# Hybrid transformer layer with gated recurrence, short convolutions, pooling and feed-forward

A Trainium2 kernel in Tile, and a series of changes to it. Each change is traced through the code, then its result is given.

The kernel projects a normalised activation through weight blocks, runs convolution, recurrence and pooling branches, mixes them, and finishes with a feed-forward stage, an embedding gate and norms. Operands are split into `hi` and `lo` F32R parts, and `products` sums three matmuls per term in PSUM banks from `psA` (three slots) and `psB` (five slots). Python generators driven by `Flow`, an estimated clock, decide the order in which instructions are emitted, and `tc.manual_schedule()` keeps that order on each engine queue. `Event` objects order producers before consumers, while `Slots` objects such as `mm_slots` and `pre_slots` delay the emission of a tile's first write until earlier tiles of its tag have had their last reads emitted. Tile adds the semaphores and gives a tile its slot at its first write.

## The inputs

The reference program's inputs, by name, type and shape:

~~~text
x: float32 [1, 1024, 1024]
p: float32 [1, 1, 1024, 256]
norm1_g: float32 [1, 1024]
w_in: float32 [1, 1024, 3080]
conv_qkv: float32 [1, 4, 1536]
a_log: float32 [1, 4]
dt_bias: float32 [1, 4]
onorm_g: float32 [1, 128]
pool_w: float32 [1, 4, 64, 64]
pool_scale: float32 [1, 256]
sconv_w: float32 [1, 3, 256]
w_out: float32 [1, 1024, 1024]
norm2_g: float32 [1, 1024]
w_gate: float32 [1, 1024, 2816]
w_up: float32 [1, 1024, 2816]
w_down: float32 [1, 2816, 1024]
ple_proj: float32 [1, 256, 1024]
ple_gate: float32 [1, 1024, 1024]
final_g: float32 [1024]
~~~

## The kernel

This version passes the check below. Parts that the changes do not touch are left out, as marked.

~~~python
import heapq
from contextlib import ExitStack
import concourse.bass as bass
import concourse.tile as tile
from concourse import mybir
from concourse.masks import make_identity
from concourse._compat import with_exitstack
F32 = mybir.dt.float32
F32R = mybir.dt.float32r
AF = mybir.ActivationFunctionType
ALU = mybir.AluOpType
PSUM = bass.MemoryType.PSUM
DRAM = bass.MemoryType.DRAM
P = 128
S = 1024
HALF = 512
D = 1024
KT = 8
NH = 4
NT = 8
NFF = 22
EPS = 1e-6
V_N1, V_N2, V_FG, V_TAP, V_STAP, V_PS, V_ON = 0, 8, 16, 24, 72, 78, 80
V_IWIN, V_ICNT, V_ALOG, V_DT = 81, 83, 115, 119
NV = 123
T_R, T_F, T_T, T_32, T_64 = 0.216, 0.223, 0.115, 0.045, 0.1
class Flow:
    def __init__(self):
        self.now, self.seq, self.due, self.free, self.chain = 0.0, 0, [], {}, 0.0
    def left(self):
        return max(0.0, self.chain - self.now) + 0.15
    def lag(self, name):
        return max(0.0, self.free.get(name, 0.0) - self.now) + 0.05
    def pe(self, cost):
        self.now += cost
        self.chain = max(self.chain, self.now)
    def take(self, slots):
        for ev in slots.take():
            self.until(ev)
    def spawn(self, gen, delay=0.0):
        self.seq += 1
        heapq.heappush(self.due, (self.now + delay, self.seq, gen))
    def step(self):
# ... lines 44 to 56 left out
        else:
            self.spawn(gen, max(delay, ev.at + delay - self.now if ev is not None else 0.0))
    def tick(self, cost):
        self.now = self.chain = self.now + cost
        while self.due and self.due[0][0] <= self.now:
            self.step()
    def until(self, *events):
        while not all(e.done for e in events):
            self.now = max(self.now, self.due[0][0])
            self.step()
class Engine:
    def __init__(self, flow, engine, name):
        self.flow, self.engine, self.name = flow, engine, name
    def cost(self, op, a, kw):
        out = kw.get("out", a[0] if a else None)
        n = 1
        for d in out.shape[1:]:
            n *= d
        if self.name == "act":
            return 0.08 + 0.00083 * n + 0.1 * sum(not isinstance(kw.get(k, 0.0), float) for k in ("scale", "bias")) \
                + 0.1 * ("accum_out" in kw)
        if self.name == "pool":
            return 0.25 + (0.142 if kw.get("op") == ALU.pow else 0.001) * n
        fast = op in ("tensor_scalar", "tensor_copy") and "in_" not in kw
        return 0.07 + n * (0.0083 if op == "reciprocal" else 0.00052 if fast or op == "memset" else 0.00104)
    def __getattr__(self, op):
        f = getattr(self.engine, op)
        if op == "dma_start":
            return f
        def call(*a, **kw):
            fl = self.flow
            fl.chain = max(fl.free.get(self.name, 0.0), fl.now, fl.chain) + self.cost(op, a, kw)
            fl.free[self.name] = fl.chain
            return f(*a, **kw)
        return call
class Event:
    def __init__(self, flow, count=1):
        self.flow, self.count, self.done, self.at, self.waiting = flow, count, False, 0.0, []
    def set(self, delay=0.0):
        self.count -= 1
        self.at = max(self.at, self.flow.now + delay)
        if self.count == 0:
            self.done = True
            for gen, d in self.waiting:
                self.flow.spawn(gen, self.at - self.flow.now + d)
class Slots:
    def __init__(self, flow, n):
        self.flow, self.n, self.queue = flow, n, []
    def take(self):
        if self.n == 0:
            self.queue.append(Event(self.flow))
            yield self.queue[-1]
        else:
            self.n -= 1
    def after(self, n):
        left = [n]
        def used():
            left[0] -= 1
            if left[0] == 0:
                self.give()
        return used
    def give(self):
        if self.queue:
            self.queue.pop(0).set()
        else:
            self.n += 1
@with_exitstack
def kernel_body(
    ctx: ExitStack,
    tc: tile.TileContext,
# ... lines 127 to 139 left out
):
    nc = tc.nc
    pe, sync = nc.tensor, nc.sync
    ctx.enter_context(tc.manual_schedule())
    fl = Flow()
    vec, act, pool = Engine(fl, nc.vector, "vec"), Engine(fl, nc.scalar, "act"), Engine(fl, nc.gpsimd, "pool")
    const = ctx.enter_context(tc.tile_pool(name="const", bufs=1))
    stg = ctx.enter_context(tc.tile_pool(name="stg", bufs=2))
    psA = ctx.enter_context(tc.tile_pool(name="psA", bufs=3, space=PSUM))
    psB = ctx.enter_context(tc.tile_pool(name="psB", bufs=5, space=PSUM))
    scr = ctx.enter_context(tc.tile_pool(name="scr", bufs=1, space=DRAM))
    gen = ctx.enter_context(tc.tile_pool(name="gen", bufs=49))
    ldx = ctx.enter_context(tc.tile_pool(name="ldx", bufs=1))
    uid = [0]
    def nm(s):
        uid[0] += 1
        return f"{s}_{uid[0]}"
    def unit(dtype=F32, shape=(P, HALF)):
        return gen.tile(list(shape), dtype, tag="u", name=nm("u"))
    def load(src, tag, pool_, shape=(P, HALF)):
        t = pool_.tile(list(shape), F32, tag=tag, name=nm(tag))
        sync.dma_start(out=t, in_=src)
        return t
    mm_slots, held = Slots(fl, 3), set()
    def bank(small=False):
        if small:
            return psB.tile([P, HALF], F32, tag="dn", name=nm("dn"))
        fl.take(mm_slots)
        ps = psA.tile([P, HALF], F32, tag="mm", name=nm("mm"))
        held.add(id(ps))
        return ps
    def free(ps):
        if id(ps) in held:
            held.remove(id(ps))
            mm_slots.give()
    def bc(col, n):
        return col.unsqueeze(2).broadcast_to([col.shape[0], col.shape[1], n])
    def q4(ap):
        return ap.rearrange("p (t c) -> p t c", c=P)
    def half(hf):
        return slice(hf * HALF, (hf + 1) * HALF)
    vt = const.tile([P, NV], F32, name="vt")
    ident = const.tile([P, P], F32, name="ident")
    make_identity(nc, ident)
    ones = const.tile([P, P], F32, name="ones")
    pool.memset(ones, 1.0)
    triu = const.tile([P, P], F32, name="triu")
    pool.affine_select(out=triu, in_=ones, pattern=[[1, P]], compare_op=ALU.is_ge,
                       fill=0.0, base=0, channel_multiplier=-1)
    mhalf = const.tile([P, 8], F32, name="mhalf")
    pool.memset(mhalf, -0.5)
    def split(raw, hi, lo):
        act.copy(out=hi, in_=raw)
        vec.tensor_tensor(out=lo, in0=raw, in1=hi.bitcast(F32), op=ALU.subtract)
    def split_unit(raw, u=unit):
        hi, lo = u(F32R), u(F32R)
        split(raw, hi, lo)
        return hi, lo
    def w_tiles(hp=None, th="wh", tl="wl"):
        hp = hp or stg
        return (hp.tile([P, KT, P], F32R, tag=th, name=nm(th)),
                hp.tile([P, KT, P], F32R, tag=tl, name=nm(tl)))
    class Weights:
        def __init__(self, srcs):
            self.srcs, self.raw, self.running, self.ready = list(srcs), [], [], []
        def fetch(self):
            if self.srcs and len(self.raw) < 2:
                src, kind = self.srcs.pop(0)
                raw = stg.tile([P, KT, P], F32, tag="wr", name=nm("wr"))
                sync.dma_start(out=raw, in_=src)
                self.raw.append((raw, kind))
        def split_next(self):
            raw, kind = self.raw.pop(0)
            hi, lo = w_tiles(*kind())
            for k in (slice(0, 4), slice(4, 8)):
                split(raw[:, k, :], hi[:, k, :], lo[:, k, :])
                yield fl.left()
            self.ready.append((hi, lo))
            self.fetch()
        def prepare(self, n=1):
            for _ in range(n):
                if self.raw:
                    self.running.append(self.split_next())
                    fl.spawn(self.running[-1])
        def next(self):
            while not self.ready:
                for _ in self.running.pop(0):
                    pass
            self.running = [g for g in self.running if g.gi_frame is not None]
            return self.ready.pop(0)
    def mm(out, lhsT, rhs, start, stop):
        pe.matmul(out=out, lhsT=lhsT, rhs=rhs, start=start, stop=stop)
    def products(out, terms, quantum=6):
        n, c = len(terms), 0
        for i, (wh, wl, ah, al) in enumerate(terms):
            for lhsT, rhs in ((wh, ah), (wh, al), (wl, ah)):
                mm(out, lhsT, rhs, i == 0 and lhsT is wh and rhs is ah, i == n - 1 and lhsT is wl)
                c += 1
                if c % quantum == 0 or c == 3 * n:
                    fl.tick(T_R * out.shape[-1] / HALF * (quantum if c % quantum == 0 else c % quantum))
    def gemm(w, acts, order=range(KT), small=False):
        ps = bank(small)
        products(ps, [(w[0][:, k, :], w[1][:, k, :]) + acts[k] for k in order])
        return ps
    ph1 = ctx.enter_context(ExitStack())
    one = ph1.enter_context(tc.tile_pool(name="one", bufs=1))
    pre = ph1.enter_context(tc.tile_pool(name="pre", bufs=3))
    ldz = ph1.enter_context(tc.tile_pool(name="ldz", bufs=4))
    kq_slots, ldw_slots, pre_slots = Slots(fl, 9), Slots(fl, 3), Slots(fl, 3)
    def big(dtype=F32):
        return one.tile([P, S], dtype, tag="kq", bufs=9, name=nm("kq"))
    def load_wt(src):
        t = one.tile(list(src.shape), F32, tag="ldw", bufs=3, name=nm("ldw"))
        sync.dma_start(out=t, in_=src)
        return t
    def small(shape, name):
        return one.tile(list(shape), F32, name=name)
    N0 = 3
    w0 = [w_tiles(), w_tiles(), tuple(big(F32R).rearrange("p (k c) -> p k c", c=P) for _ in range(2))]
    raw0 = [stg.tile([P, KT, P], F32, tag="wr", name=nm("wr")) for _ in range(2)]
# ... lines 260 to 263 left out
    def x_load():
        if len(xq) < 16:
            k, hf = divmod(len(xq), 2)
            x = unit()
            sync.dma_start(out=x, in_=xT[k, :, half(hf)])
            xq.append(x)
    def w0_load(b, r):
        sync.dma_start(out=raw0[b][:, r], in_=w_in[first[b], :, r])
# ... lines 272 to 289 left out
    sync.dma_start(out=abr, in_=w_ab)
    hT = [[None] * KT, [None] * KT]
    ssq1 = [None, None]
    x_ev = [[Event(fl) for _ in range(2)] for _ in range(KT)]
    x_done = [Event(fl, KT), Event(fl, KT)]
    w0_ev = [[Event(fl), Event(fl)] for _ in range(N0)]
    def w0_split(b, r, ev):
        split(raw0[b][:, r], w0[b][0][:, r], w0[b][1][:, r])
        ev.set(fl.left())
    def x_proc():
        todo = {(0, 0): (0, ra, 0), (0, 1): (1, ra, 0), (1, 0): (2, ra, 0),
                (2, 0): (0, rb, 1), (2, 1): (1, rb, 1), (3, 0): (2, rb, 1)}
        for k in range(KT):
            for hf in range(2):
                if (k, hf) in todo:
                    b, r, e = todo[k, hf]
                    w0_split(b, r, w0_ev[b][e])
                x = xq[2 * k + hf]
                g = vt[:, V_N1 + k:V_N1 + k + 1]
                hi, lo = unit(F32R), unit(F32R)
                act.activation(out=hi, in_=x, func=AF.Copy, scale=g)
                vec.scalar_tensor_tensor(out=lo, in0=x, scalar=g, in1=hi.bitcast(F32),
                                         op0=ALU.mult, op1=ALU.subtract)
                hT[hf][k] = (hi, lo)
                x_ev[k][hf].set(fl.left())
                sq = unit()
                act.activation(out=sq, in_=x, func=AF.Square)
                if k == 0:
                    ssq1[hf] = sq
                else:
                    pool.tensor_tensor(out=ssq1[hf], in0=ssq1[hf], in1=sq, op=ALU.add)
                x_done[hf].set(fl.left())
                x_load()
                yield fl.lag("act")
        kq_slots.give()
    def rstd(ssq, n=4):
        ps = bank(True)
        for t in range(n):
            mm(ps[:, t:t + 1], ssq[:, t * P:(t + 1) * P], ones[:, 0:1], True, True)
        fl.pe(n * T_F)
        ms = const.tile([P, 4], F32, tag="ms", bufs=2, name=nm("ms"))
        vec.tensor_scalar(out=ms[:, 0:n], in0=ps[:, 0:n], scalar1=1.0 / D, scalar2=EPS,
                          op0=ALU.mult, op1=ALU.add)
        rs = const.tile([P, 4], F32, tag="rs", bufs=2, name=nm("rs"))
        pool.tensor_tensor(out=rs[:, 0:n], in0=ms[:, 0:n], in1=mhalf[:, 0:n], op=ALU.pow)
        yield fl.left()
        return rs
    def rows(rs, dg, n=4):
        for t in range(n):
            vec.tensor_scalar(out=dg[:, t * P:(t + 1) * P], in0=ident, scalar1=rs[:, t:t + 1],
                              scalar2=None, op0=ALU.mult)
        yield fl.left()
        ps = bank(True)
        mm(ps[:, 0:n * P], ones, dg[:, 0:n * P], True, True)
        fl.pe(n * T_R)
        return ps
    rstdB, rs1 = [None, None], [None, None]
    rs_done = [Event(fl), Event(fl)]
    rstd_done = [Event(fl), Event(fl)]
    def rstd1(hf):
        yield x_done[hf]
        rs1[hf] = yield from rstd(ssq1[hf])
        rs_done[hf].set(0.0)
        ps = yield from rows(rs1[hf], unit())
        rstdB[hf] = unit()
        act.copy(out=rstdB[hf], in_=ps)
        rstd_done[hf].set(fl.left())
    fl.spawn(x_proc(), 3.5)
    for hf in range(2):
        fl.spawn(rstd1(hf))
    beta, ekl, egl = (small([P, NT, NH], n) for n in ("beta", "ekl", "egl"))
    gce = small([P, 2, 32], "gce")
    gc = gce[:, 0, :].rearrange("p (t h) -> p t h", h=NH)
    egc = gce[:, 1, :].rearrange("p (t h) -> p t h", h=NH)
    gc_d = scr.tile([2, NT, NH, P], F32, name="gc_d")
    w_d = scr.tile([NH, 2, P, HALF], F32, name="w_d")
    gates_done = Event(fl)
    w_done = [Event(fl, 2) for _ in range(NH)]
    def gates(ps):
        yield rs_done[0]
        yield rs_done[1]
        abt = small([P, NT, 16], "abt")
        for hf in range(2):
            r = slice(4 * hf, 4 * hf + 4)
            vec.tensor_tensor(out=abt[:, r, :], in0=ps[:, 0:NT * 16].rearrange("p (t c) -> p t c", c=16)[:, r, :],
                              in1=bc(rs1[hf], 16), op=ALU.mult)
        def g32(name):
            return small([P, NT, NH], name)
        def rep(o):
            return vt[:, o:o + NH].unsqueeze(1).broadcast_to([P, NT, NH])
        ya, yb, un, den, s2, pol, gg = (g32(n) for n in ("ya", "yb", "un", "den", "s2", "pol", "gg"))
        vec.tensor_tensor(out=ya, in0=abt[:, :, 0:4], in1=abt[:, :, 8:12], op=ALU.add)
        vec.tensor_tensor(out=yb, in0=abt[:, :, 4:8], in1=abt[:, :, 12:16], op=ALU.add)
        vec.tensor_tensor(out=ya, in0=ya, in1=rep(V_DT), op=ALU.add)
        ea = small([P, NH], "ea")
        act.activation(out=ea, in_=vt[:, V_ALOG:V_ALOG + NH], func=AF.Exp)
        act.activation(out=un, in_=ya, func=AF.Abs)
        act.activation(out=un, in_=un, func=AF.Exp, scale=-1.0)
        act.activation(out=beta, in_=yb, func=AF.Exp, scale=-1.0)
        vec.tensor_scalar(out=den, in0=un, scalar1=2.0, scalar2=None, op0=ALU.add)
        vec.reciprocal(out=den, in_=den)
        vec.tensor_tensor(out=un, in0=un, in1=den, op=ALU.mult)
        vec.tensor_tensor(out=s2, in0=un, in1=un, op=ALU.mult)
        vec.tensor_scalar(out=pol, in0=s2, scalar1=1.0 / 17.0, scalar2=None, op0=ALU.mult)
        for n in (15, 13, 11, 9, 7, 5, 3):
            vec.scalar_tensor_tensor(out=pol, in0=pol, scalar=1.0 / n, in1=s2, op0=ALU.add, op1=ALU.mult)
        vec.scalar_tensor_tensor(out=pol, in0=pol, scalar=1.0, in1=un, op0=ALU.add, op1=ALU.mult)
        vec.tensor_scalar(out=ya, in0=ya, scalar1=0.0, scalar2=None, op0=ALU.max)
        vec.scalar_tensor_tensor(out=ya, in0=pol, scalar=2.0, in1=ya, op0=ALU.mult, op1=ALU.add)
        vec.scalar_tensor_tensor(out=gg, in0=ya, scalar=-1.0,
                                 in1=ea.unsqueeze(1).broadcast_to([P, NT, NH]),
                                 op0=ALU.mult, op1=ALU.mult)
        vec.tensor_scalar(out=beta, in0=beta, scalar1=1.0, scalar2=None, op0=ALU.add)
        vec.reciprocal(out=beta, in_=beta)
        yield fl.left()
# ... lines 405 to 411 left out
        vec.tensor_copy(out=gl, in_=ps[:, 32:64])
        act.activation(out=gce[:, 1, :], in_=gce[:, 0, :], func=AF.Exp)
        vec.tensor_tensor(out=ekl.rearrange("p t h -> p (t h)"), in0=gl, in1=gce[:, 0, :], op=ALU.subtract)
        act.activation(out=ekl, in_=ekl, func=AF.Exp)
        act.activation(out=egl.rearrange("p t h -> p (t h)"), in_=gl, func=AF.Exp)
        yield fl.left()
        ps = bank(True)
        pe.transpose(out=ps[0:64, 0:P], in_=gce.rearrange("p a c -> p (a c)"), identity=ident)
        fl.pe(T_T)
        gcT = small([64, P], "gcT")
        vec.tensor_copy(out=gcT, in_=ps[0:64, 0:P])
        sync.dma_start(out=gc_d.rearrange("a t h c -> (a t h) c"), in_=gcT)
        gates_done.set()
        ws = []
        todo = [(h, hf) for h in range(NH) for hf in range(2)]
        for h, hf in todo:
            w = unit(shape=(P, 4, P))
            sync.dma_start(out=w, in_=gc_d[0, hf * 4:hf * 4 + 4, h, :].partition_broadcast(P))
            ws.append(w)
        yield 4.5
        for (h, hf), w in zip(todo, ws):
            for t in range(4):
                vec.tensor_scalar(out=w[:, t, :], in0=w[:, t, :], scalar1=gc[:, hf * 4 + t, h:h + 1],
                                  scalar2=None, op0=ALU.subtract)
            act.activation(out=w, in_=w, func=AF.Abs)
            act.activation(out=w, in_=w, func=AF.Exp, scale=-1.0)
            act.dma_start(out=q4(w_d[h, hf]), in_=w)
            w_done[h].set(fl.left() + 2.6)
            yield fl.left()
    def conv_evac(tap, dst, ready):
        prev, used = [None], pre_slots.after(2)
        def evac(ps, hf):
            yield rstd_done[1]
            yield from pre_slots.take()
            t = pre.tile([P, HALF + 3], F32, tag="pre", name=nm("pre"))
            if hf == 0:
                pool.memset(t[:, 0:3], 0.0)
            else:
                act.copy(out=t[:, 0:3], in_=prev[0][:, HALF:HALF + 3])
                used()
            vec.tensor_tensor(out=t[:, 3:], in0=ps, in1=rstdB[hf], op=ALU.mult)
            free(ps)
            prev[0] = t
            a = dst(hf)
            act.activation(out=a, in_=q4(t[:, 0:HALF]), func=AF.Copy, scale=vt[:, tap:tap + 1])
            yield fl.left()
            for i in range(1, 4):
                vec.scalar_tensor_tensor(out=a, in0=q4(t[:, i:i + HALF]),
                                         scalar=vt[:, tap + i:tap + i + 1],
                                         in1=a, op0=ALU.mult, op1=ALU.add)
                yield fl.left()
            used() if hf == 0 else pre_slots.give()
            act.activation(out=a, in_=a, func=AF.Silu)
            ready[hf].set(fl.left())
        return evac
    def z_evac(h):
        def evac(ps, hf):
            t = unit()
            vec.tensor_tensor(out=t, in0=ps, in1=rstdB[hf], op=ALU.mult)
            free(ps)
            act.activation(out=t, in_=t, func=AF.Silu)
            act.dma_start(out=zs_d[h, hf], in_=t)
            z_done[h][hf].set(fl.left() + 2.6)
            yield 0
        return evac
    def events(*shape):
        if len(shape) == 1:
            return [Event(fl) for _ in range(shape[0])]
        return [events(*shape[1:]) for _ in range(shape[0])]
# ... lines 481 to 485 left out
    k_ev, q_ev, v_ev, l_ev, vb_ev, q2_ev, z_done = (events(NH, 2) for _ in range(7))
    ssk = small([P, NH, 2, NT], "ssk")
    bt2, cfr, cfv, osq, of = (small([P, NH, NT], n) for n in ("bt2", "cfr", "cfv", "osq", "of"))
    zs_d = scr.tile([NH, 2, P, HALF], F32, name="zs_d")
    U = small([P, 2, NT, P], "U")
    EA = small([64, 2, NT, 64], "EA")
# ... lines 492 to 494 left out
    ld_d = scr.tile([2, 2, NT, 4, 32, 32], F32, name="ld_d")
    td_d = scr.tile([2, 2, 2, NT, 4, 32, 16], F32, name="td_d")
    def sumsq(ps, h, s, hf):
        for t in range(4):
            jk = one.tile([P, P], F32, tag="jk", bufs=2, name=nm("jk"))
            act.activation(out=jk, in_=ps[:, t * P:(t + 1) * P], func=AF.Square,
                           accum_out=ssk[:, h, s, hf * 4 + t:hf * 4 + t + 1])
    def transposes(src):
        ps = bank(True)
        for t in range(4):
            pe.transpose(out=ps[:, t * P:(t + 1) * P], in_=src[:, t, :], identity=ident)
        fl.pe(4 * T_T)
        return ps
    def k_prep(h, hf):
# ... lines 509 to 516 left out
        rk = one.tile([P, 4], F32, tag="rk", bufs=3, name=nm("rk"))
# ... lines 518 to 543 left out
    def q_prep(h, hf):
        yield q_ev[h][hf]
        ps = transposes(kq[h][hf][:, :, 1, :])
        sumsq(ps, h, 1, hf)
        q2_ev[h][hf].set(fl.left())
    def v_prep(h, hf):
        yield v_ev[h][hf]
        yield l_ev[h][hf]
        ps = transposes(vv[h][hf])
        vb[h][hf] = unit(shape=(P, 4, P))
        vec.tensor_tensor(out=vb[h][hf], in0=q4(ps), in1=bc(cfv[:, h, hf * 4:hf * 4 + 4], P),
                          op=ALU.mult)
        vb_ev[h][hf].set(fl.left())
    u_ev = events(2)
    def pair_solve(pr):
# ... lines 559 to 586 left out
        E = unit(shape=(P, 2, NT, 32))
# ... lines 588 to 609 left out
        X = unit()
# ... lines 611 to 623 left out
        def c32(ap):
            return ap.rearrange("p (i t c) -> p i t c", i=2, c=32)
# ... lines 626 to 668 left out
    def pair_scan(pr, finish):
        St = [None, None]
        A = [[None, None], [None, None]]
# ... lines 672 to 681 left out
        for t in range(NT):
# ... lines 683 to 690 left out
            if t > 0:
# ... lines 692 to 695 left out
                for i, h in enumerate(hs):
                    r.append(one.tile([P, P], F32, tag="r", bufs=3, name=nm("r")))
# ... lines 698 to 706 left out
            vn = one.tile([P, 2, P], F32, tag="vn", bufs=2, name=nm("vn"))
# ... lines 708 to 711 left out
            if t < NT - 1:
# ... lines 713 to 715 left out
                for i, h in enumerate(hs):
                    sn = one.tile([P, P], F32, tag="st", bufs=4, name=nm("st"))
# ... lines 718 to 731 left out
            for i, h in enumerate(hs):
                jk = one.tile([P, P], F32, tag="jk", bufs=2, name=nm("jk"))
# ... lines 734 to 742 left out
    def o_finish(h, hf, finish):
# ... lines 744 to 747 left out
        m = one.tile([P, 4], F32, tag="om", bufs=4, name=nm("om"))
# ... lines 749 to 762 left out
    mx_d = scr.tile([KT, 2, P, HALF], F32, name="mx_d")
# ... lines 764 to 766 left out
    def to_dram(k, hf, t):
        pool.dma_start(out=mx_d[k, hf], in_=t)
        mx_ev[k][hf].set(fl.left() + 2.6)
        yield 0
    def to_mix(k, hf, t):
        yield in_done[hf]
        mix[hf][k] = split_unit(t)
        if k not in (2, 3, 7):
            ldw_slots.give()
        mix_done[hf].set(fl.left())
    def reload():
        for hf in range(2):
            yield in_done[hf]
            for k in (4, 5, 6, 0, 1):
                yield mx_ev[k][hf]
                yield from ldw_slots.take()
                t = load_wt(mx_d[k, hf])
                fl.spawn(to_mix(k, hf, t), 2.6)
                yield fl.left()
    def sconv_evacs(c, finish):
        bufc, prod, used = {}, {}, pre_slots.after(2)
        c_ev, h_ev = events(2), events(2)
        def use_c(ps, hf):
            t = unit()
            vec.tensor_tensor(out=t, in0=ps, in1=rstdB[hf], op=ALU.mult)
            free(ps)
            bufc[hf] = t
            yield 0
        def use_h(ps, hf):
            yield from pre_slots.take()
            t = pre.tile([P, HALF + 3], F32, tag="pre", name=nm("pre"))
            if hf == 0:
                pool.memset(t[:, 0:3], 0.0)
            else:
                act.copy(out=t[:, 0:3], in_=prod[0][0][:, HALF:HALF + 3])
                used()
            vec.tensor_tensor(out=t[:, 3:], in0=ps, in1=rstdB[hf], op=ALU.mult)
            free(ps)
            vec.tensor_tensor(out=t[:, 3:], in0=t[:, 3:], in1=bufc[hf], op=ALU.mult)
            a = bufc[hf]
            tap = V_STAP + c * 3
            act.activation(out=a, in_=t[:, 1:1 + HALF], func=AF.Copy, scale=vt[:, tap:tap + 1])
            prod[hf] = (t, a)
            yield fl.left()
            for i in range(1, 3):
                vec.scalar_tensor_tensor(out=a, in0=t[:, 1 + i:1 + i + HALF],
                                         scalar=vt[:, tap + i:tap + i + 1],
                                         in1=a, op0=ALU.mult, op1=ALU.add)
                yield fl.left()
            used() if hf == 0 else pre_slots.give()
            vec.tensor_tensor(out=a, in0=a, in1=rstdB[hf], op=ALU.mult)
        def use_b(ps, hf):
            a = prod[hf][1]
            vec.tensor_tensor(out=a, in0=ps, in1=a, op=ALU.mult)
            free(ps)
            yield from finish(6 + c, hf, a)
        return use_c, use_h, use_b
    pw_sb = small([P, 2, P], "pw_sb")
    pool.memset(pw_sb, 0.0)
    for g in range(4):
        r = slice(64 * (g % 2), 64 * (g % 2) + 64)
        sync.dma_start(out=pw_sb[r, g // 2, r], in_=pool_w[g])
    HB = 16
    def pool_evac(c):
        xs = [None]
        n_ev = Event(fl, 2)
        def evac(ps, hf):
            if hf == 0:
                xs[0] = big()
                fl.spawn(pool_rest(c, xs, n_ev))
            vec.tensor_tensor(out=xs[0][:, half(hf)], in0=ps, in1=rstdB[hf], op=ALU.mult)
            free(ps)
            n_ev.set(fl.left())
            yield 0
        return evac
    def pool_rest(c, xs, n_ev):
        yield n_ev
        xs = xs[0]
        yield from kq_slots.take()
        sa = big()
        lv = (2, 4) if c == 0 else (8, 16)
        vec.tensor_copy(out=sa[:, 0:1], in_=xs[:, 0:1])
        vec.tensor_tensor(out=sa[:, 1:], in0=xs[:, 1:], in1=xs[:, :S - 1], op=ALU.add)
        yield fl.left()
        sh = 2
        while sh < lv[1]:
            r = slice(0, P) if sh < lv[0] else slice(64, P)
            for a0, b0 in ((HALF, S), (sh, HALF)):
                tt = unit()
                vec.tensor_tensor(out=tt[r, 0:b0 - a0], in0=sa[r, a0:b0], in1=sa[r, a0 - sh:b0 - sh],
                                  op=ALU.add)
                vec.tensor_copy(out=sa[r, a0:b0], in_=tt[r, 0:b0 - a0])
                yield fl.left()
            sh *= 2
        first = one.tile([P, HB], F32, tag="plf", bufs=1, name=nm("plf"))
        vec.tensor_tensor(out=first, in0=sa[:, 0:HB], in1=vt[:, V_ICNT + c * HB:V_ICNT + (c + 1) * HB],
                          op=ALU.mult)
        vec.tensor_tensor(out=first, in0=first, in1=xs[:, 0:HB], op=ALU.subtract)
        vec.scalar_tensor_tensor(out=sa, in0=sa, scalar=vt[:, V_IWIN + c:V_IWIN + c + 1],
                                 in1=xs, op0=ALU.mult, op1=ALU.subtract)
        vec.tensor_copy(out=sa[:, 0:HB], in_=first)
        yield fl.left()
        for hf in range(2):
            ps = bank(True)
            mm(ps, pw_sb[:, c, :], sa[:, half(hf)], True, True)
            fl.pe(4 * T_R)
            t = unit()
            act.activation(out=t, in_=ps, func=AF.Copy, scale=vt[:, V_PS + c:V_PS + c + 1])
            yield from to_dram(4 + c, hf, t)
        kq_slots.give()
        kq_slots.give()
    def mk_dst(kind, h):
        def dst(hf):
            if kind == "v":
                vv[h][hf] = unit(shape=(P, 4, P))
                return vv[h][hf]
            if kind == "k":
                kq[h][hf] = big().rearrange("p (t a c) -> p t a c", a=2, c=P)
            return kq[h][hf][:, :, 0 if kind == "k" else 1, :]
        return dst
    PLE = ((0, 0, HALF), (1, 0, HALF // 2), (1, HALF // 2, HALF))
# ... lines 888 to 910 left out
    for h in range(NH):
        for hf in range(2):
            for f in (k_prep, q_prep, v_prep):
                fl.spawn(f(h, hf))
    for pr in range(2):
        fl.spawn(pair_solve(pr))
        fl.spawn(pair_scan(pr, to_mix if pr else to_dram))
    fl.spawn(reload())
    banks = [[bank(b == 2 or b + hf == 2) for hf in range(2)] for b in range(N0)]
    assert tuple(b for b, _, _ in blocks[:N0]) == first
    for k in range(KT):
        for b in range(N0):
            for hf in range(2):
                fl.until(x_ev[k][hf], w0_ev[b][k // 4])
                (wh, wl), (ah, al) = w0[b], hT[hf][k]
                mm(banks[b][hf], wh[:, k, :], ah, k == 0, False)
                mm(banks[b][hf], wh[:, k, :], al, False, False)
                mm(banks[b][hf], wl[:, k, :], ah, False, k == KT - 1)
                fl.tick(3 * T_R)
            if k == KT // 2 and b < 2:
                wts.fetch()
            if k == KT - 1 and b == 0:
                wts.prepare()
    for b in range(N0):
        for sl in blocks[b][2]:
            fl.take(sl)
        for hf in range(2):
            fl.spawn(blocks[b][1](banks[b][hf], hf), 0.1)
    abw = one.tile([P, KT, 16], F32R, name="abw")
    abz = one.tile([P, KT, 16], F32R, name="abz")
    pool.memset(abz.bitcast(F32), 0.0)
    act.copy(out=abw[:, :, 0:8], in_=abr)
    act.copy(out=abz[:, :, 0:8], in_=abr)
    vec.tensor_tensor(out=abw[:, :, 8:16], in0=abr, in1=abw[:, :, 0:8].bitcast(F32), op=ALU.subtract)
    ps = bank(True)
    for t in range(NT):
        for k in range(KT):
            for i, ab in enumerate((abw, abz)):
                mm(ps[:, t * 16:t * 16 + 16], hT[t // 4][k][i][:, (t % 4) * P:(t % 4 + 1) * P], ab[:, k, :],
                   k + i == 0, k + i == KT)
        fl.tick(16 * T_32)
    fl.spawn(gates(ps))
    kq_slots.give()
    kq_slots.give()
    for n, (blk, evac, slots) in enumerate(blocks[N0:]):
        for sl in slots:
            fl.take(sl)
        w = wts.next()
        for hf in range(2):
            ps = gemm(w, hT[hf])
            fl.spawn(evac(ps, hf), 0.3)
            if hf == 0:
                wts.prepare()
            if blk == blocks[-1][0]:
                in_done[hf].set(0.3)
    x1 = [[None] * KT, [None] * KT]
    h2 = [[None] * KT, [None] * KT]
# ... lines 968 to 970 left out
    h2_ev = [Event(fl, KT), Event(fl, KT)]
    xl_ = []
    def xl_load(n):
        if n < 2 * KT:
            xl_.append(load(xT[n % KT, :, half(n // KT)], "ldx", ldx))
    def out_evac(ps, j, hf):
        xl = xl_.pop(0)
        x = x1[hf][j] = unit()
        vec.tensor_tensor(out=x, in0=ps, in1=xl, op=ALU.add)
        free(ps)
        xl_load(hf * KT + j + 1)
        if j == 0:
            ssq2[hf] = unit()
            act.activation(out=ssq2[hf], in_=x, func=AF.Square)
        else:
            sq = unit()
            act.activation(out=sq, in_=x, func=AF.Square)
            yield fl.left()
            vec.tensor_tensor(out=ssq2[hf], in0=ssq2[hf], in1=sq, op=ALU.add)
        x1_ev[hf].set(fl.left())
    def norm2(hf):
        yield x1_ev[hf]
        rs = yield from rstd(ssq2[hf])
        ps = yield from rows(rs, unit())
        yield 0.3
        for j in range(KT):
            t = unit()
            vec.scalar_tensor_tensor(out=t, in0=x1[hf][j], scalar=vt[:, V_N2 + j:V_N2 + j + 1], in1=ps,
                                     op0=ALU.mult, op1=ALU.mult)
            h2[hf][j] = split_unit(t)
            h2_ev[hf].set(fl.left())
            yield fl.left()
    xl_load(0)
    for hf in range(2):
        fl.until(mix_done[hf])
        fl.spawn(norm2(hf))
        for j in range(KT):
            w = wts.next()
            wts.prepare()
            ps = gemm(w, mix[hf], order=korder)
            fl.spawn(out_evac(ps, j, hf), 0.3)
    ph1.close()
    gen2 = ctx.enter_context(tc.tile_pool(name="gen2", bufs=22))
    wd = ctx.enter_context(tc.tile_pool(name="wd", bufs=4))
    def unit2(dtype=F32):
        return gen2.tile([P, HALF], dtype, tag="u2", name=nm("u2"))
    x2 = [[None] * KT, [None] * KT]
    x2_ev = [Event(fl, KT), Event(fl, KT)]
    def down_evac(ps, j, hf, last):
        vec.tensor_tensor(out=x1[hf][j], in0=ps, in1=x1[hf][j], op=ALU.add)
        yield fl.left()
        if last:
            x2[hf][j] = split_unit(x1[hf][j])
            x2_ev[hf].set(fl.left())
    def down(group, last=False):
        for hf in range(2):
            for j in range(KT):
                ps = bank(True)
                products(ps, [(w[0][:, j, :], w[1][:, j, :]) + a[hf] for w, a in group])
                fl.spawn(down_evac(ps, j, hf, last), 0.3)
    def ff_gate(ps, t):
        act.activation(out=t, in_=ps, func=AF.Silu)
        free(ps)
        yield 0
    def ff_up(ps, t, a, hf):
        vec.tensor_tensor(out=t, in0=ps, in1=t, op=ALU.mult)
        free(ps)
        yield fl.left()
        a[hf] = split_unit(t, unit2)
    pH = [[None, None], [None, None]]
    def p_proc():
        ps_ = [[load_unit2(pT[k, :, half(hf)]) for k in range(2)] for hf in range(2)]
        yield 3.0
        for hf in range(2):
            for k in range(2):
                pH[hf][k] = split_unit(ps_[hf][k], unit2)
                yield fl.left()
        p_ev.set()
    def load_unit2(src):
        t = unit2()
        sync.dma_start(out=t, in_=src)
        return t
    p_ev = Event(fl)
    group = []
    for f in range(NFF):
        wg = wts.next()
        ts_, a = [unit2(), unit2()], [None, None]
        for hf in range(2):
            fl.until(h2_ev[hf])
            ps = gemm(wg, h2[hf])
            fl.spawn(ff_gate(ps, ts_[hf]), 0.3)
            if hf == 0:
                wts.prepare()
        wu = wts.next()
        for hf in range(2):
            ps = gemm(wu, h2[hf])
            fl.spawn(ff_up(ps, ts_[hf], a, hf), 0.3)
            if hf == 0:
                wts.prepare(2)
# ... lines 1070 to 1073 left out
        group.append((wdn, a))
    fl.spawn(p_proc())
    wts.prepare(2)
    fl.tick(2.0)
    down(group, last=True)
    def gate_evac(ps, pp, j, hf, r, ssq, ev):
        n = r.stop - r.start
        t = unit2()
        act.activation(out=t[:, 0:n], in_=ps[:, 0:n], func=AF.Sigmoid)
        free(ps)
        yield fl.left()
        vec.tensor_tensor(out=t[:, 0:n], in0=t[:, 0:n], in1=pp[:, 0:n], op=ALU.mult)
        x = x1[hf][j][:, r]
        vec.tensor_tensor(out=x, in0=t[:, 0:n], in1=x, op=ALU.add)
        yield fl.left()
        if j == 0:
            ssq.append(t)
            act.activation(out=t[:, 0:n], in_=x, func=AF.Square)
        else:
            act.activation(out=t[:, 0:n], in_=x, func=AF.Square)
            yield fl.left()
            vec.tensor_tensor(out=ssq[0][:, 0:n], in0=ssq[0][:, 0:n], in1=t[:, 0:n], op=ALU.add)
        ev.set(fl.left())
    fin = Event(fl, len(PLE))
    def norm3(hf, r, ssq, ev):
# ... lines 1099 to 1103 left out
        for j in range(KT):
# ... lines 1105 to 1108 left out
            yield fl.left()
        fin.set()
    pw = [wts.next(), wts.next()]
    def embed(hf, r, j):
        ps = bank(True)
        products(ps[:, 0:r.stop - r.start],
                 [(pw[k][0][:, j, :], pw[k][1][:, j, :]) + tuple(a[:, r] for a in pH[hf][k]) for k in range(2)])
        return ps
# ... lines 1117 to 1133 left out
def layout(inputs):
    import numpy as np
    a = {k: np.asarray(v) for k, v in inputs.items()}
    def c(v):
        return np.ascontiguousarray(v)
    def blocks(w):
        k, n = w.shape
        return c(w.reshape(k // P, P, n // P, P).transpose(2, 1, 0, 3))
    def cols(v):
        return v.reshape(-1, P).T
    w_in = a["w_in"][0]
    AD = 512
# ... lines 1146 to 1171 left out
def kernel(**inputs):
# ... lines 1173 to 1177 left out
    for name, arr in layout(inputs).items():
        arrays[f"in_{name}_dram"] = arr
        args.append(nc.dram_tensor(f"in_{name}_dram", arr.shape, mybir.dt.from_np(arr.dtype),
                                   kind="ExternalInput").ap())
    args.append(nc.dram_tensor("out_0_dram", (KT, P, S), F32, kind="ExternalOutput").ap())
# ... lines 1183 to 1188 left out
~~~

## The check

Each version is built for the chip and then run in the instruction-level simulator with its race detector on. The run must end, and the outputs must be finite and agree with the reference within bounds. A version can fail by a data race (a PSUM bank conflict among them), a semaphore race, a deadlock, NaN or inf, wrong values, a read of memory that it has not written, or a refusal by the build. The simulator fills memory that was never written with NaN and refuses most reads of bytes that still belong to an earlier tile. Tile gives a tile its slot at its first write; tiles of one tag take their slots in the order in which the code first writes them, while other ready work may be reordered; a deadlock over slots is found when the kernel is built.

## Change 1, to the kernel above

~~~diff
--- before.py
+++ after.py
@@ -308,12 +308,12 @@
                 g = vt[:, V_N1 + k:V_N1 + k + 1]
                 hi, lo = unit(F32R), unit(F32R)
                 act.activation(out=hi, in_=x, func=AF.Copy, scale=g)
+                sq = unit()
+                act.activation(out=sq, in_=x, func=AF.Square)
                 vec.scalar_tensor_tensor(out=lo, in0=x, scalar=g, in1=hi.bitcast(F32),
                                          op0=ALU.mult, op1=ALU.subtract)
                 hT[hf][k] = (hi, lo)
                 x_ev[k][hf].set(fl.left())
-                sq = unit()
-                act.activation(out=sq, in_=x, func=AF.Square)
                 if k == 0:
                     ssq1[hf] = sq
                 else:
@@ -365,9 +365,14 @@
     w_d = scr.tile([NH, 2, P, HALF], F32, name="w_d")
     gates_done = Event(fl)
     w_done = [Event(fl, 2) for _ in range(NH)]
-    def gates(ps):
+    def gates(ab_sb):
         yield rs_done[0]
         yield rs_done[1]
+        ps = bank(True)
+        for t in range(NT):
+            pe.transpose(out=ps[:, t * 16:(t + 1) * 16], in_=ab_sb[t // 4][0:16, (t % 4) * P:(t % 4 + 1) * P],
+                         identity=ident[0:16, 0:16])
+        fl.pe(8 * T_T)
         abt = small([P, NT, 16], "abt")
         for hf in range(2):
             r = slice(4 * hf, 4 * hf + 4)
@@ -942,14 +947,15 @@
     act.copy(out=abw[:, :, 0:8], in_=abr)
     act.copy(out=abz[:, :, 0:8], in_=abr)
     vec.tensor_tensor(out=abw[:, :, 8:16], in0=abr, in1=abw[:, :, 0:8].bitcast(F32), op=ALU.subtract)
-    ps = bank(True)
-    for t in range(NT):
+    ab_sb = [unit(), unit()]
+    for hf in range(2):
+        ps = bank(True)
         for k in range(KT):
             for i, ab in enumerate((abw, abz)):
-                mm(ps[:, t * 16:t * 16 + 16], hT[t // 4][k][i][:, (t % 4) * P:(t % 4 + 1) * P], ab[:, k, :],
-                   k + i == 0, k + i == KT)
-        fl.tick(16 * T_32)
-    fl.spawn(gates(ps))
+                mm(ps[0:16, :], ab[:, k, :], hT[hf][k][i], k + i == 0, k + i == KT)
+            fl.tick(2 * T_R)
+        act.copy(out=ab_sb[hf][0:16, :], in_=ps[0:16, :])
+    fl.spawn(gates(ab_sb), 0.6)
     kq_slots.give()
     kq_slots.give()
     for n, (blk, evac, slots) in enumerate(blocks[N0:]):
~~~

The change moves the `Square` of `x` ahead of the `lo` subtraction in `x_proc`, and computes the gate projections with `abw` and `abz` stationary, copying each half to `ab_sb` for `gates` to transpose. Two things are to be checked: whether the transposed `ps` holds the token-by-column layout that `abt` reads, and whether the pools behind `unit()` and `bank(True)` can serve the new tiles without a circular wait.

`mm(ps[0:16, :], ab[:, k, :], hT[hf][k][i], ...)` contracts 128 partitions and leaves 16 projection rows by 512 tokens. Its start flag holds only at k = 0, i = 0 and its stop flag only at k = 7, i = 1, so 16 matmuls form one group. `act.copy` fills rows 0 to 15 of `ab_sb[hf]`. `gates` transposes the `[16, 128]` block of half `t // 4` into `ps[:, t * 16:(t + 1) * 16]`. Eight blocks fill columns 0 to 127, which `abt` reads with c = 16, so the layout holds and every byte read was written.

Each loop bank is copied before the loop takes its next bank, and `gates` reads its bank with no `yield` between. Three `dn` tiles of the first blocks, one loop bank and one bank written and read within a single step, as in `rstd` or `rows`, make five, the size of `psB`. The moved `Square` permutes writes inside one unbroken step. At the projections, 32 `hT` units plus two each of `ssq1`, `dg`, `rstdB` and `ab_sb` make 40 of 49, an evacuation of the first blocks takes at most one more unit per half, six in all, and `ab_sb` is last read before `gates` takes its eight `ws` units. No circular wait forms.

Verdict: it passes the check.

Result: the version passed the check.

## Change 2, to the kernel above

~~~diff
--- before.py
+++ after.py
@@ -164,14 +164,7 @@
     def bank(small=False):
         if small:
             return psB.tile([P, HALF], F32, tag="dn", name=nm("dn"))
-        fl.take(mm_slots)
-        ps = psA.tile([P, HALF], F32, tag="mm", name=nm("mm"))
-        held.add(id(ps))
-        return ps
-    def free(ps):
-        if id(ps) in held:
-            held.remove(id(ps))
-            mm_slots.give()
+        return psA.tile([P, HALF], F32, tag="mm", name=nm("mm"))
     def bc(col, n):
         return col.unsqueeze(2).broadcast_to([col.shape[0], col.shape[1], n])
     def q4(ap):
@@ -439,7 +432,7 @@
             w_done[h].set(fl.left() + 2.6)
             yield fl.left()
     def conv_evac(tap, dst, ready):
-        prev, used = [None], pre_slots.after(2)
+        prev = [None]
         def evac(ps, hf):
             yield rstd_done[1]
             yield from pre_slots.take()
@@ -448,9 +441,8 @@
                 pool.memset(t[:, 0:3], 0.0)
             else:
                 act.copy(out=t[:, 0:3], in_=prev[0][:, HALF:HALF + 3])
-                used()
+                pre_slots.give()
             vec.tensor_tensor(out=t[:, 3:], in0=ps, in1=rstdB[hf], op=ALU.mult)
-            free(ps)
             prev[0] = t
             a = dst(hf)
             act.activation(out=a, in_=q4(t[:, 0:HALF]), func=AF.Copy, scale=vt[:, tap:tap + 1])
@@ -460,7 +452,8 @@
                                          scalar=vt[:, tap + i:tap + i + 1],
                                          in1=a, op0=ALU.mult, op1=ALU.add)
                 yield fl.left()
-            used() if hf == 0 else pre_slots.give()
+            if hf == 1:
+                pre_slots.give()
             act.activation(out=a, in_=a, func=AF.Silu)
             ready[hf].set(fl.left())
         return evac
@@ -468,7 +461,6 @@
         def evac(ps, hf):
             t = unit()
             vec.tensor_tensor(out=t, in0=ps, in1=rstdB[hf], op=ALU.mult)
-            free(ps)
             act.activation(out=t, in_=t, func=AF.Silu)
             act.dma_start(out=zs_d[h, hf], in_=t)
             z_done[h][hf].set(fl.left() + 2.6)
@@ -784,12 +776,11 @@
                 fl.spawn(to_mix(k, hf, t), 2.6)
                 yield fl.left()
     def sconv_evacs(c, finish):
-        bufc, prod, used = {}, {}, pre_slots.after(2)
+        bufc, prod = {}, {}
         c_ev, h_ev = events(2), events(2)
         def use_c(ps, hf):
             t = unit()
             vec.tensor_tensor(out=t, in0=ps, in1=rstdB[hf], op=ALU.mult)
-            free(ps)
             bufc[hf] = t
             yield 0
         def use_h(ps, hf):
@@ -799,9 +790,8 @@
                 pool.memset(t[:, 0:3], 0.0)
             else:
                 act.copy(out=t[:, 0:3], in_=prod[0][0][:, HALF:HALF + 3])
-                used()
+                pre_slots.give()
             vec.tensor_tensor(out=t[:, 3:], in0=ps, in1=rstdB[hf], op=ALU.mult)
-            free(ps)
             vec.tensor_tensor(out=t[:, 3:], in0=t[:, 3:], in1=bufc[hf], op=ALU.mult)
             a = bufc[hf]
             tap = V_STAP + c * 3
@@ -813,12 +803,12 @@
                                          scalar=vt[:, tap + i:tap + i + 1],
                                          in1=a, op0=ALU.mult, op1=ALU.add)
                 yield fl.left()
-            used() if hf == 0 else pre_slots.give()
+            if hf == 1:
+                pre_slots.give()
             vec.tensor_tensor(out=a, in0=a, in1=rstdB[hf], op=ALU.mult)
         def use_b(ps, hf):
             a = prod[hf][1]
             vec.tensor_tensor(out=a, in0=ps, in1=a, op=ALU.mult)
-            free(ps)
             yield from finish(6 + c, hf, a)
         return use_c, use_h, use_b
     pw_sb = small([P, 2, P], "pw_sb")
@@ -835,7 +825,6 @@
                 xs[0] = big()
                 fl.spawn(pool_rest(c, xs, n_ev))
             vec.tensor_tensor(out=xs[0][:, half(hf)], in0=ps, in1=rstdB[hf], op=ALU.mult)
-            free(ps)
             n_ev.set(fl.left())
             yield 0
         return evac
@@ -977,7 +966,6 @@
         xl = xl_.pop(0)
         x = x1[hf][j] = unit()
         vec.tensor_tensor(out=x, in0=ps, in1=xl, op=ALU.add)
-        free(ps)
         xl_load(hf * KT + j + 1)
         if j == 0:
             ssq2[hf] = unit()
@@ -1030,11 +1018,9 @@
                 fl.spawn(down_evac(ps, j, hf, last), 0.3)
     def ff_gate(ps, t):
         act.activation(out=t, in_=ps, func=AF.Silu)
-        free(ps)
         yield 0
     def ff_up(ps, t, a, hf):
         vec.tensor_tensor(out=t, in0=ps, in1=t, op=ALU.mult)
-        free(ps)
         yield fl.left()
         a[hf] = split_unit(t, unit2)
     pH = [[None, None], [None, None]]
@@ -1080,7 +1066,6 @@
         n = r.stop - r.start
         t = unit2()
         act.activation(out=t[:, 0:n], in_=ps[:, 0:n], func=AF.Sigmoid)
-        free(ps)
         yield fl.left()
         vec.tensor_tensor(out=t[:, 0:n], in0=t[:, 0:n], in1=pp[:, 0:n], op=ALU.mult)
         x = x1[hf][j][:, r]
~~~

The change removes the `mm_slots` accounting and `free` from the `psA` banks, and gives the first half's `pre_slots` slot back once the second half has copied its three columns. Two things are to be checked: whether each `mm` bank's evacuation never waits on matmuls queued behind that bank's next first write, and whether the first half's tap reads of `t` precede anything waiting for its `pre` slot.

`bank()` no longer takes from `mm_slots`, so a `gemm` can be emitted before the reads of the three banks in use, with PE work needed elsewhere queued behind it. That is a fault, but the first three blocks write each `psA` slot only once, and their evacuations already break at the other place.

Pool `pre` has three slots and `pre_slots` three tokens. Evacuations parked on `rstd_done[1]` are all respawned by its one `set`, and each that gets a token emits up to its first `yield fl.left()`, which lasts at least 0.15. One convolution's hf 0 takes a token (2 left), its hf 1 another (1), and the three-column copy gives one back (2). The next convolution's hf 0 and hf 1 take both (0). Four `pre` tiles now exist, and no tap on the first three has been emitted.

VectorE's queue is strict FIFO (the Trainium skill, "PSUM — Partial Sum Buffer"). The fourth tile's `vec.tensor_tensor(out=t[:, 3:], ...)` waits for a slot, and every slot needs a tap that lies behind it on vec. Weight `split` subtractions queue there too, so `wr` tiles stay held. The build deadlocks.

Verdict: it deadlocks.

Result: the version deadlocked.

~~~text
DeadlockException: Deadlock detected!
Tile wr_111_771 (needed by I-772, InstDMACopy from kernel.py::202) is waiting for a slot of tag 'wr' of pool 'stg' (bufs=2); all of that tag's slots are held by wr_66_354, wr_92_485.
Tile pre_103_548 (needed by I-550, InstTensorTensor from kernel.py::90) is waiting for a slot of tag 'pre' of pool 'pre' (bufs=3); all of that tag's slots are held by pre_100_539, pre_102_544, pre_98_534.
If the tiles on a line above must be live at the same time, raise bufs= for their tag or give some of them another tag.
  line 1168, in kernel: with tile.TileContext(nc) as tc:
~~~

## Change 3, to the kernel above

~~~diff
--- before.py
+++ after.py
@@ -108,13 +108,6 @@
             yield self.queue[-1]
         else:
             self.n -= 1
-    def after(self, n):
-        left = [n]
-        def used():
-            left[0] -= 1
-            if left[0] == 0:
-                self.give()
-        return used
     def give(self):
         if self.queue:
             self.queue.pop(0).set()
@@ -160,18 +153,10 @@
         t = pool_.tile(list(shape), F32, tag=tag, name=nm(tag))
         sync.dma_start(out=t, in_=src)
         return t
-    mm_slots, held = Slots(fl, 3), set()
     def bank(small=False):
         if small:
             return psB.tile([P, HALF], F32, tag="dn", name=nm("dn"))
-        fl.take(mm_slots)
-        ps = psA.tile([P, HALF], F32, tag="mm", name=nm("mm"))
-        held.add(id(ps))
-        return ps
-    def free(ps):
-        if id(ps) in held:
-            held.remove(id(ps))
-            mm_slots.give()
+        return psA.tile([P, HALF], F32, tag="mm", name=nm("mm"))
     def bc(col, n):
         return col.unsqueeze(2).broadcast_to([col.shape[0], col.shape[1], n])
     def q4(ap):
@@ -439,7 +424,7 @@
             w_done[h].set(fl.left() + 2.6)
             yield fl.left()
     def conv_evac(tap, dst, ready):
-        prev, used = [None], pre_slots.after(2)
+        prev = [None]
         def evac(ps, hf):
             yield rstd_done[1]
             yield from pre_slots.take()
@@ -448,9 +433,8 @@
                 pool.memset(t[:, 0:3], 0.0)
             else:
                 act.copy(out=t[:, 0:3], in_=prev[0][:, HALF:HALF + 3])
-                used()
+                pre_slots.give()
             vec.tensor_tensor(out=t[:, 3:], in0=ps, in1=rstdB[hf], op=ALU.mult)
-            free(ps)
             prev[0] = t
             a = dst(hf)
             act.activation(out=a, in_=q4(t[:, 0:HALF]), func=AF.Copy, scale=vt[:, tap:tap + 1])
@@ -460,7 +444,8 @@
                                          scalar=vt[:, tap + i:tap + i + 1],
                                          in1=a, op0=ALU.mult, op1=ALU.add)
                 yield fl.left()
-            used() if hf == 0 else pre_slots.give()
+            if hf == 1:
+                pre_slots.give()
             act.activation(out=a, in_=a, func=AF.Silu)
             ready[hf].set(fl.left())
         return evac
@@ -468,7 +453,6 @@
         def evac(ps, hf):
             t = unit()
             vec.tensor_tensor(out=t, in0=ps, in1=rstdB[hf], op=ALU.mult)
-            free(ps)
             act.activation(out=t, in_=t, func=AF.Silu)
             act.dma_start(out=zs_d[h, hf], in_=t)
             z_done[h][hf].set(fl.left() + 2.6)
@@ -784,12 +768,11 @@
                 fl.spawn(to_mix(k, hf, t), 2.6)
                 yield fl.left()
     def sconv_evacs(c, finish):
-        bufc, prod, used = {}, {}, pre_slots.after(2)
+        bufc, prod = {}, {}
         c_ev, h_ev = events(2), events(2)
         def use_c(ps, hf):
             t = unit()
             vec.tensor_tensor(out=t, in0=ps, in1=rstdB[hf], op=ALU.mult)
-            free(ps)
             bufc[hf] = t
             yield 0
         def use_h(ps, hf):
@@ -799,9 +782,8 @@
                 pool.memset(t[:, 0:3], 0.0)
             else:
                 act.copy(out=t[:, 0:3], in_=prod[0][0][:, HALF:HALF + 3])
-                used()
+                pre_slots.give()
             vec.tensor_tensor(out=t[:, 3:], in0=ps, in1=rstdB[hf], op=ALU.mult)
-            free(ps)
             vec.tensor_tensor(out=t[:, 3:], in0=t[:, 3:], in1=bufc[hf], op=ALU.mult)
             a = bufc[hf]
             tap = V_STAP + c * 3
@@ -813,12 +795,12 @@
                                          scalar=vt[:, tap + i:tap + i + 1],
                                          in1=a, op0=ALU.mult, op1=ALU.add)
                 yield fl.left()
-            used() if hf == 0 else pre_slots.give()
+            if hf == 1:
+                pre_slots.give()
             vec.tensor_tensor(out=a, in0=a, in1=rstdB[hf], op=ALU.mult)
         def use_b(ps, hf):
             a = prod[hf][1]
             vec.tensor_tensor(out=a, in0=ps, in1=a, op=ALU.mult)
-            free(ps)
             yield from finish(6 + c, hf, a)
         return use_c, use_h, use_b
     pw_sb = small([P, 2, P], "pw_sb")
@@ -835,7 +817,6 @@
                 xs[0] = big()
                 fl.spawn(pool_rest(c, xs, n_ev))
             vec.tensor_tensor(out=xs[0][:, half(hf)], in0=ps, in1=rstdB[hf], op=ALU.mult)
-            free(ps)
             n_ev.set(fl.left())
             yield 0
         return evac
@@ -977,7 +958,6 @@
         xl = xl_.pop(0)
         x = x1[hf][j] = unit()
         vec.tensor_tensor(out=x, in0=ps, in1=xl, op=ALU.add)
-        free(ps)
         xl_load(hf * KT + j + 1)
         if j == 0:
             ssq2[hf] = unit()
@@ -1030,11 +1010,9 @@
                 fl.spawn(down_evac(ps, j, hf, last), 0.3)
     def ff_gate(ps, t):
         act.activation(out=t, in_=ps, func=AF.Silu)
-        free(ps)
         yield 0
     def ff_up(ps, t, a, hf):
         vec.tensor_tensor(out=t, in0=ps, in1=t, op=ALU.mult)
-        free(ps)
         yield fl.left()
         a[hf] = split_unit(t, unit2)
     pH = [[None, None], [None, None]]
@@ -1080,7 +1058,6 @@
         n = r.stop - r.start
         t = unit2()
         act.activation(out=t[:, 0:n], in_=ps[:, 0:n], func=AF.Sigmoid)
-        free(ps)
         yield fl.left()
         vec.tensor_tensor(out=t[:, 0:n], in0=t[:, 0:n], in1=pp[:, 0:n], op=ALU.mult)
         x = x1[hf][j][:, r]
~~~

The change deletes `Slots.after`, `mm_slots`, `held` and `free`, so `psA` banks are taken unguarded and the first half's `pre_slots` slot is given back right after the three-column copy. Two things are to be checked: whether the remaining taps on the first half's `pre` tile cannot queue behind its successor's writes, and whether every reused `mm` bank is evacuated without needing later PE work.

In `conv_evac`, hf 0 takes one of three `pre_slots` tokens, writes `t`, seeds `a` and yields; its three `vec.scalar_tensor_tensor` taps, which read `t`, are emitted after that yield. hf 1 takes a second token, emits the three-column `act.copy` and at once calls `pre_slots.give()`. One `rstd_done[1].set` respawns all waiting evacuations for the same Flow time, and each `yield fl.left()` adds at least 0.15. For two convolution blocks the tokens therefore run 3, 2, 1, 2 after the give, 1, 0, and four `pre` tiles are opened before any tap.

The pool has three slots, each held by a tile with taps still to come. The fourth tile's `vec.tensor_tensor(out=t[:, 3:], ...)` needs a slot and stands on vec ahead of those taps. Vec runs in order, so the taps wait for the write and the write waits for the taps. `split` subtractions pile up behind it and keep the `wr` tiles.

The unguarded `mm` banks are a second fault, since a `gemm` may now precede the reads of all three banks. The first three blocks use each `psA` slot once, so the `pre` circle comes first and the build deadlocks.

Verdict: it deadlocks.

Result: the version deadlocked.

~~~text
DeadlockException: Deadlock detected!
Tile wr_111_771 (needed by I-772, InstDMACopy from kernel.py::194) is waiting for a slot of tag 'wr' of pool 'stg' (bufs=2); all of that tag's slots are held by wr_66_354, wr_92_485.
Tile pre_103_548 (needed by I-550, InstTensorTensor from kernel.py::90) is waiting for a slot of tag 'pre' of pool 'pre' (bufs=3); all of that tag's slots are held by pre_100_539, pre_102_544, pre_98_534.
If the tiles on a line above must be live at the same time, raise bufs= for their tag or give some of them another tag.
  line 1160, in kernel: with tile.TileContext(nc) as tc:
~~~
